# A change to a kernel

A Trainium2 kernel in raw Bass. Each change is traced through the code before it is run; then its result is given, and at the end why.

## The inputs

From the reference program:

~~~python
D_MODEL = 1024
BATCH = 1
SEQ = 1024
DEPTH = 2
N_MIXERS = 2
N_ATTN_LAYERS = (DEPTH + 1) // 2
N_MLSTM_LAYERS = DEPTH // 2
ATTN_HEADS = 16
ATTN_HEAD_DIM = D_MODEL // ATTN_HEADS
DILATION_PATTERNS = ((128, 1), (512, 4), (2048, 16))
N_GROUPS = len(DILATION_PATTERNS)
ATTN_GROUP_WIDTH = ATTN_HEADS * ATTN_HEAD_DIM
ATTN_IN_WIDTH = 3 * N_GROUPS * ATTN_GROUP_WIDTH
REL_BUCKETS = 32
REL_MAX_DISTANCE = 2048
MLSTM_HEADS = 4
MLSTM_V_DIM = D_MODEL // MLSTM_HEADS
MLSTM_QK_DIM = MLSTM_V_DIM // 2
MLSTM_CHUNK = 64
CONV_WIDTH = 4
MLSTM_QK_WIDTH = 2 * MLSTM_HEADS * MLSTM_QK_DIM
MLSTM_VW = MLSTM_HEADS * MLSTM_V_DIM
MLSTM_IN_WIDTH = MLSTM_QK_WIDTH + MLSTM_VW + D_MODEL + 2 * MLSTM_HEADS
D_FF = 4 * D_MODEL
EPS = 1e-6
kernel_name = "hybrid_dilated_attn_mlstm_trunk"
_drawn_inputs = setup_inputs
def setup_inputs(seed: int = 0) -> dict:
    key = jax.random.key(seed)
    ks = jax.random.split(key, 20)
    f32 = jnp.float32
    res_scale = (2.0 * DEPTH) ** -0.5
    nrm = lambda k, shape, sc: jax.random.normal(k, shape, f32) * sc
    f_bias = jnp.linspace(3.0, 6.0, MLSTM_HEADS, dtype=f32)
    gate_bias = jnp.concatenate([
        nrm(ks[9], (N_MLSTM_LAYERS, MLSTM_HEADS), 0.1),
        f_bias[None] + nrm(ks[10], (N_MLSTM_LAYERS, MLSTM_HEADS), 0.1)], axis=-1)
    return {
        "x": nrm(ks[0], (BATCH, SEQ, D_MODEL), 1.0),
        "mixer_norm": 1.0 + nrm(ks[1], (DEPTH, D_MODEL), 0.02),
        "mlp_norm": 1.0 + nrm(ks[2], (DEPTH, D_MODEL), 0.02),
        "rel_bias": nrm(ks[3], (REL_BUCKETS, N_GROUPS, ATTN_HEADS), 0.5),
        "attn_w_in": nrm(ks[4], (N_ATTN_LAYERS, D_MODEL, ATTN_IN_WIDTH), D_MODEL ** -0.5),
        "attn_q_gain": 1.0 + nrm(ks[5], (N_ATTN_LAYERS, N_GROUPS, ATTN_HEAD_DIM), 0.02),
        "attn_k_gain": 1.0 + nrm(ks[6], (N_ATTN_LAYERS, N_GROUPS, ATTN_HEAD_DIM), 0.02),
        "attn_w_out": nrm(ks[7], (N_ATTN_LAYERS, ATTN_GROUP_WIDTH, D_MODEL), ATTN_GROUP_WIDTH ** -0.5 * res_scale),
        "mlstm_w_in": nrm(ks[8], (N_MLSTM_LAYERS, D_MODEL, MLSTM_IN_WIDTH), D_MODEL ** -0.5),
        "mlstm_gate_bias": gate_bias,
        "mlstm_conv_w": nrm(ks[11], (N_MLSTM_LAYERS, CONV_WIDTH, MLSTM_QK_WIDTH), CONV_WIDTH ** -0.5),
        "mlstm_conv_b": nrm(ks[12], (N_MLSTM_LAYERS, MLSTM_QK_WIDTH), 0.02),
        "mlstm_out_gain": 1.0 + nrm(ks[13], (N_MLSTM_LAYERS, MLSTM_HEADS, MLSTM_V_DIM), 0.02),
        "mlstm_w_out": nrm(ks[14], (N_MLSTM_LAYERS, MLSTM_VW, D_MODEL), MLSTM_VW ** -0.5 * res_scale),
        "mlp_w_in": nrm(ks[15], (DEPTH, D_MODEL, D_FF), D_MODEL ** -0.5),
        "mlp_w_out": nrm(ks[16], (DEPTH, D_FF, D_MODEL), D_FF ** -0.5 * res_scale),
    }
def setup_inputs(seed=0):
    import zlib
    import numpy as np
    out = dict(_drawn_inputs(seed))
    spreads = {}
    factors = {'mixer_norm': 7.587,
     'mlp_norm': 3.364,
     'attn_q_gain': 8.0,
     'attn_k_gain': 8.0,
     'mlstm_conv_b': 200.0,
     'mlstm_out_gain': 186.36}
    for name, (base, spread) in spreads.items():
        noise = np.random.default_rng([zlib.crc32(name.encode()), seed]).standard_normal(out[name].shape)
        drawn = base * np.exp(spread * noise) if base else spread * noise
        out[name] = __import__('jax').numpy.asarray(drawn.astype(out[name].dtype))
    for name, factor in factors.items():
        out[name] = (out[name] * factor).astype(out[name].dtype)
    return out
~~~

## The kernel

This version passes the check below. Parts that the changes do not touch are left out, as marked.

~~~python
import math
from contextlib import ExitStack, contextmanager
import numpy as np
import concourse.bass as bass
from concourse import mybir
F32 = mybir.dt.float32
F32R = mybir.dt.float32r
ALU = mybir.AluOpType
ACT = mybir.ActivationFunctionType
AX = mybir.AxisListType
P = 128
DM = 1024
SEQ = 1024
KT = DM // P
TT = SEQ // P
HALF = 512
# ... lines 17 to 19 left out
HEADS = 16
HD = DM // HEADS
PAIRS = HEADS // 2
SECTIONS = PAIRS * NG
# ... lines 24 to 48 left out
def split_matmul(pe, out, a_hi, a_lo, b_hi, b_lo, first, last):
    pe.matmul(out, a_hi, b_hi, start=first, stop=False)
    pe.matmul(out, a_hi, b_lo, start=False, stop=False)
    return pe.matmul(out, a_lo, b_hi, start=False, stop=last)
# ... lines 53 to 87 left out
    for st in range(LAST_SUPER + 1):
        for j in range(TT):
            step(st, j)
class AttentionBuffers:
    def __init__(self, nc, ctx):
# ... lines 93 to 97 left out
        self.prob = sb("prob", [P, 2, 2, 2 * P])
        self.x_tiles = [b[:, i, :] for b in (self.v_raw, self.o_g0, self.w_bc) for i in range(2)]
        self.x_tiles += [self.o_g2[:, 0, :], self.prob[:].rearrange("p a h k -> p (a h k)")]
def attention_phase(nc, ones, ident, buffers, total, norm_gain, hT_hi, hT_lo, x_dram, rel_bias, onehot, wqkv, q_gain, k_gain,
                    bias_dram, yT_dram):
    with ExitStack() as ctx:
        sb = lambda n, s, d=F32: ctx.enter_context(nc.sbuf_tensor(n, s, d))
        ps = lambda n, s: ctx.enter_context(nc.psum_tensor(n, s, F32))
# ... lines 106 to 111 left out
        qk_hi = sb("qk_hi", [P, 2, 2, SEQ], F32R)
        qk_lo = sb("qk_lo", [P, 2, 2, SEQ], F32R)
# ... lines 114 to 133 left out
        neg_max = sb("neg_max", [P, 2, 2 * TT])
        stat_rows = sb("stat_rows", [4 * TT, P])
        w_bc, prob = buffers.w_bc, buffers.prob
        v_raw = buffers.v_raw[:].rearrange("p s (u c) -> p s u c", c=P)
        o_raw = [buffers.o_g0, total[:].rearrange("p (o t) -> p o t", o=1), buffers.o_g2]
        v_out = sb("v_out", [P, 2, P])
        x_tiles = buffers.x_tiles
        squares = [total[:]] + [shared[k % 2][:].rearrange("p g x -> p (g x)")[:, 0:SEQ] for k in range(1, KT)]
        compact = sb("compact", [64, NG, 2, 2, 16])
        top = sb("top", [64, 2, 16])
        diff = sb("diff", [64, NG, 2, 16])
        grown = sb("grown", [64, NG, 2, 16])
        part = sb("part", [64, NG, 2, 16])
        den = sb("den", [64, 2, 16])
        share = sb("share", [64, NG, 2, 16])
        ps_qk = [ps(f"ps_qk{i}", [P, HALF]) for i in range(2)]
        ps_t = ps("ps_t", [P, HALF])
        ps_s = [ps(f"ps_s{h}", [P, HALF]) for h in range(2)]
        ps_p = ps("ps_p", [P, HALF])
        ps_o = ps("ps_o", [P, HALF])
        ps_bias = [ps_p, ps_o, ps_s[0]]
        ps_mean = ps_s[1]
        stat_dram = nc.dram_tensor("stat_dram", [NG, 2, 2, SEQ], F32, kind="Internal").ap()
        v_dram = nc.dram_tensor("v_dram", [2, SEQ, P], F32, kind="Internal").ap()
        share_dram = nc.dram_tensor("share_dram", [NG, 2, SEQ], F32, kind="Internal").ap()
        raw_in = [sem(f"raw_in{i}") for i in range(4)]
        gains_in = sem("gains_in")
        bias_in = [sem(f"bias_in{g}") for g in range(NG)]
        w_hi_done, w_lo_done = sem("w_hi_done"), sem("w_lo_done")
        qk_mm, turned = sem("qk_mm"), sem("turned")
        scored, p_turned, pv_done = sem("scored"), sem("p_turned"), sem("pv_done")
        squared, reduced, rs_done, qkn_done = sem("squared"), sem("reduced"), sem("rs_done"), sem("qkn_done")
        var_done = sem("var_done")
        turn_hi, turn_lo = sem("turn_hi"), sem("turn_lo")
        v_kept, v_stored, v_in = sem("v_kept"), [sem(f"v_stored{i}") for i in range(2)], [sem(f"v_in{i}") for i in range(2)]
        v_hi_done, v_lo_done = sem("v_hi_done"), sem("v_lo_done")
        maxed, neg_done, exp_done = sem("maxed"), sem("neg_done"), sem("exp_done")
        p_hi_done, p_lo_done, o_done = sem("p_hi_done"), sem("p_lo_done"), sem("o_done")
        rows_done, rows_out = sem("rows_done"), sem("rows_out")
        compact_in = [sem(f"compact_in{g}") for g in range(2)]
        merge, diff_done, grown_done, share_done = sem("merge"), sem("diff_done"), sem("grown_done"), sem("share_done")
        share_out, wbc_in = sem("share_out"), [sem(f"wbc_in{i}") for i in range(2)]
        y_step, y_out = sem("y_step"), sem("y_out")
        set_done, half_set = sem("set_done"), sem("half_set")
        x_in, norm_in = [sem(f"x_in{k}") for k in range(KT)], sem("norm_in")
        h_hi_done, h_lo_done = sem("h_hi_done"), sem("h_lo_done")
        even_squared, odd_squared, summed = sem("even_squared"), sem("odd_squared"), sem("summed")
        mean_mm, mean_done, root_done = sem("mean_mm"), sem("mean_done"), sem("root_done")
        rel_in, hot_in, filled, zeroed, unit_set = sem("rel_in"), sem("hot_in"), sem("filled"), sem("zeroed"), sem("unit_set")
        bias_mm, bias_copied, bias_out = sem("bias_mm"), sem("bias_copied"), sem("bias_out")
        block = ctx.enter_context(nc.Block())
        def has_unit(st, j, back):
            return TT <= TT * st + j - back < TT * (SECTIONS + 1)
        def unit(st, j, back):
            sec, u = divmod(TT * (st - 1) + j - back, TT)
            return sec, u
        def v_loads(sec):
            return 64 * (sec // NG) + (16, 32, 64)[sec % NG]
        def unit_order(sec, half):
            rows = v_dram[sec % 2, half * HALF:(half + 1) * HALF]
            if sec % NG == 0:
                return [(v_raw[:, sec % 2, 4 * half:4 * half + 4, :], rows.rearrange("(u p) c -> p u c", p=P))]
            if sec % NG == 1:
                dest = v_raw[:, sec % 2].rearrange("p (r n) c -> p r n c", n=2)[:, :, half, :]
                return [(dest, rows.rearrange("(i r) c -> i r c", r=4))]
            src = rows.rearrange("(i u b) c -> b i u c", b=2, u=TT)
            return [(v_raw[64 * b + 32 * half:64 * b + 32 * half + 32, sec % 2], src[b]) for b in range(2)]
        def halves_needed(sec, u):
            if sec % NG == 0:
                return {0: [0], 4: [1]}.get(u, [])
            if sec % NG == 1:
                return {0: [0], 1: [1]}.get(u, [])
# ... lines 206 to 211 stand in the diff
            for n in range(TT):
                sp.dma_start(x_tiles[n], x_dram[n * P:(n + 1) * P, :]).then_inc(x_in[n], 16)
                if n >= 4:
                    sp.wait_ge(w_lo_done, n - 3)
                sp.dma_start(raw[:, n % 4], wqkv[n]).then_inc(raw_in[n % 4], 16)
            sp.dma_start(gains[0:HD, 0, :], q_gain).then_inc(gains_in, 16)
            sp.dma_start(gains[HD:P, 0, :], q_gain).then_inc(gains_in, 16)
            sp.dma_start(gains[0:HD, 1, :], k_gain).then_inc(gains_in, 16)
            sp.dma_start(gains[HD:P, 1, :], k_gain).then_inc(gains_in, 16)
            for n in range(TT, TT + 4):
                sp.wait_ge(w_lo_done, n - 3)
                sp.dma_start(raw[:, n % 4], wqkv[n]).then_inc(raw_in[n % 4], 16)
            sp.dma_start(rel[0:REL_BUCKETS, :], rel_bias.rearrange("b g h -> b (g h)")).then_inc(rel_in, 16)
            sp.wait_ge(summed, KT - 1)
            sp.dma_start(hot, onehot.rearrange("g b x -> b g x")).then_inc(hot_in, 16)
            def step(st, j):
                N = st
                T = TT * N + j
                if 1 <= T <= TT * SECTIONS:
                    sec, t = divmod(T - 1, TT)
                    if sec >= 2 and t == 0:
                        for half in range(2):
                            sp.wait_ge(v_in[half], v_loads(sec - 2))
                    sp.wait_ge(v_kept, T)
                    sp.dma_start(v_dram[sec % 2, t * P:(t + 1) * P, :], v_out[:, t % 2, :]).then_inc(v_stored[t % 2], 16)
                    if t % 4 == 3:
                        if sec == 0:
                            sp.wait_ge(h_lo_done, KT)
                            sp.wait_ge(summed, KT - 1)
                        if sec >= 2:
                            sp.wait_ge(v_lo_done, TT * (sec - 1))
                        for slot in range(2):
                            sp.wait_ge(v_stored[slot], 16 * (T // 2))
                        for dest, src in unit_order(sec, t // 4):
                            sp.dma_start(dest, src).then_inc(v_in[t // 4], 16)
                if TT * st + j + 12 < TT * SECTIONS:
                    sp.wait_ge(w_lo_done, T + 9)
                    sp.dma_start(raw[:, j % 4], wqkv[T + 12]).then_inc(raw_in[j % 4], 16)
                if st == 0 and j == 4:
                    sp.wait_ge(bias_copied, NG)
                    sp.dma_start(bias_dram.rearrange("g h x -> h g x"), vec).then_inc(bias_out, 16)
                if j == (2 if st else 6) and st < SECTIONS:
                    g, pair = st % NG, st // NG
                    if st == 0:
                        sp.wait_ge(bias_out, 16)
                    if st >= NG:
                        sp.wait_ge(neg_done, TT * N - 2 * TT)
                    base = (g * HEADS + 2 * pair) * BIAS_LEN
                    if g < 2:
                        sp.dma_start(bias[g][:], bass.AP(bias_dram.tensor, base, [[1, P], [BIAS_LEN, 2], [1, 2 * P]]))\
                            .then_inc(bias_in[g], 16)
                    else:
                        sp.dma_start(bias[g][0:64], bass.AP(bias_dram.tensor, base, [[1, 64], [BIAS_LEN, 2], [1, P]]))\
                            .then_inc(bias_in[g], 16)
                        sp.dma_start(bias[g][64:P, :, 0:64],
                                     bass.AP(bias_dram.tensor, base + 64, [[1, 64], [BIAS_LEN, 2], [1, 64]]))\
                            .then_inc(bias_in[g], 16)
                if j == 2 and 2 <= st <= SECTIONS + 1 and (st - 2) % NG < 2:
                    g, pair = (st - 2) % NG, (st - 2) // NG
                    rows = 2 * pair + g + 1
                    sp.wait_ge(rows_done, rows)
                    sp.dma_start(stat_dram[g].rearrange("s h (u q) -> (s h u) q", q=P), stat_rows[:]).then_inc(rows_out, 16)
                    sp.wait_ge(rows_out, 16 * rows)
                    for s in range(2):
                        for h in range(2):
                            src = stat_dram[g, s, h]
                            if g == 0:
                                sp.dma_start(compact[:, g, s, h, :], src.rearrange("(p c) -> p c", c=16))\
                                    .then_inc(compact_in[g], 16)
                            else:
                                sp.dma_start(compact[:, g, s, h, :].rearrange("p (r c) -> p r c", r=4),
                                             src.rearrange("(r p c) -> p r c", r=4, c=4)).then_inc(compact_in[g], 16)
# ... lines 284 to 305 left out
        @block.tensor
        def _(pe):
            def step(st, j):
                N = st
                T = TT * N + j
                U = T - TT
                par = st % 2
                def products(ks):
                    if st >= SECTIONS:
                        return
                    if T >= 2 and ks[0] == 0:
                        pe.wait_ge(qkn_done, T - 1)
                        pe.wait_ge(v_kept, T - 1)
                    for k in ks:
                        if T == 0:
                            pe.wait_ge(h_lo_done, k + 1)
                        if j == 0:
                            pe.wait_ge(w_hi_done, TT * N + k + 1)
                            pe.wait_ge(w_lo_done, TT * N + k + 1)
                        mm = split_matmul(pe, ps_qk[j % 2][:, 0:W3],
                                          hT_hi[:, k, j * P:(j + 1) * P], hT_lo[:, k, j * P:(j + 1) * P],
                                          w_hi[:, par, k, :], w_lo[:, par, k, :], k == 0, k == KT - 1)
                    if ks[-1] == KT - 1:
                        mm.then_inc(qk_mm, 1)
                def turn_tiles():
                    rows = j == 1 and 2 <= st <= SECTIONS and (st - 2) % NG < 2
                    tile = 1 <= T <= TT * SECTIONS
                    if not (rows or tile):
                        return
                    if T >= 2:
                        pe.wait_ge(turn_hi, T - 1)
                        pe.wait_ge(turn_lo, T - 1)
                    if tile:
                        if T == 1:
                            pe.wait_ge(unit_set, 2)
                        pe.wait_ge(qkn_done, T)
                        for a in range(2):
                            mm = pe.transpose(ps_t[:, a * P:(a + 1) * P], qkn[:, (j - 1) % 2, a * P:(a + 1) * P], ident[:])
                    if rows:
                        pe.wait_ge(exp_done, U - 1)
                        pe.wait_ge(neg_done, U - 1)
                        mm = pe.transpose(ps_t[0:4 * TT, 3 * P:4 * P], stat[:, (st - 2) % 2, :], ident[:])
                    mm.then_inc(turned, 1)
                def weigh_values():
                    if has_unit(st, j, 2):
                        sec, u = unit(st, j, 2)
                        g = sec % NG
                        whole = TT * sec + u
                        pe.wait_ge(p_hi_done, U - 1)
                        pe.wait_ge(p_lo_done, U - 1)
                        pe.wait_ge(v_hi_done, U - 1)
                        pe.wait_ge(v_lo_done, U - 1)
                        if has_unit(st, j, 3):
                            pe.wait_ge(o_done, U - 2)
                        first = 0 if has_prev(g, u) else 1
                        for b in range(first, 2):
                            slot = (whole - 1 + b) % 3
                            mm = split_matmul(pe, ps_o[:, 0:2 * P], v_hi[:, slot, :], v_lo[:, slot, :],
                                              pT_hi[:, b, :], pT_lo[:, b, :], b == first, b == 1)
                        mm.then_inc(pv_done, 1)
                def turn_probabilities():
                    if has_unit(st, j, 1):
                        sec, u = unit(st, j, 1)
                        g = sec % NG
                        pe.wait_ge(exp_done, U)
                        if has_unit(st, j, 2):
                            pe.wait_ge(p_hi_done, U - 1)
                            pe.wait_ge(p_lo_done, U - 1)
                        for h in range(2):
                            for b in range(0 if has_prev(g, u) else 1, 2):
                                c = (2 * b + h) * P
# ... lines 377 to 399 stand in the diff
                    products(range(KT // 2, KT))
                    turn_tiles()
                elif j == 0 and st >= 1:
                    products(range(KT // 2))
                    turn_tiles()
                    products(range(KT // 2, KT))
                else:
                    products(range(KT))
                    turn_tiles()
                if T == 2:
                    bias_rows()
                weigh_values()
                if j == 0:
                    turn_probabilities()
                    scores()
                else:
                    scores()
                    turn_probabilities()
            def means():
                pe.wait_ge(summed, KT - 1)
                pe.wait_ge(unit_set, 1)
                for t in range(TT):
                    mm = pe.matmul(ps_mean[:, t:t + 1], total[:, t * P:(t + 1) * P], ones[:, 0:1], start=True, stop=True)
                mm.then_inc(mean_mm, 1)
            def bias_rows():
                pe.wait_ge(rel_in, 16)
                pe.wait_ge(hot_in, 16)
                pe.wait_ge(filled, 1)
                for g in range(NG):
                    pe.matmul(ps_bias[g][0:HEADS, 0:BIAS_LEN], rel[:, g * HEADS:(g + 1) * HEADS], hot[:, g, :],
                              start=True, stop=True).then_inc(bias_mm, 1)
            run_supersteps(step)
        @block.scalar
        def _(act):
            def hi_part(n, slot, par, k):
                act.copy(w_hi[:, par, k, :], raw[:, slot, :]).then_inc(w_hi_done, 1)
            act.wait_ge(norm_in, 16)
            for k in range(KT):
                act.wait_ge(x_in[k], 16)
                act.activation(hT_hi[:, k, :], x_tiles[k], ACT.Copy, scale=norm_g[:, k:k + 1]).then_inc(h_hi_done, 1)
                act.wait_ge(raw_in[k % 4], 16 * (k // 4 + 1))
                hi_part(k, k % 4, 0, k)
                if k % 2 == 0:
                    if k >= 3:
                        act.wait_ge(summed, k - 2)
                    act.activation(squares[k], x_tiles[k], ACT.Square).then_inc(even_squared, 1)
            act.wait_ge(set_done, 2)
            def step(st, j):
                N = st
                T = TT * N + j
                U = T - TT
                par = st % 2
                def exponentials():
                    if has_unit(st, j, 1):
                        sec, u = unit(st, j, 1)
                        g, sp_ = sec % NG, sec % 2
                        act.wait_ge(neg_done, U)
                        if has_unit(st, j, 3):
# ... lines 458 to 464 stand in the diff
                def turned_tiles():
                    if 1 <= T <= TT * SECTIONS:
                        act.wait_ge(turned, T)
                        sec, t = divmod(T - 1, TT)
                        g = sec % NG
                        for a in range(2):
                            ins = act.activation(perm_dest(qk_hi[:, sec % 2, a, :], g, t * P, P),
                                                 perm_view(ps_t[:, a * P:(a + 1) * P], g, P), ACT.Copy,
                                                 scale=gains[:, a, g:g + 1])
                        ins.then_inc(turn_hi, 1)
                def outputs():
                    if has_unit(st, j, 2):
                        sec, u = unit(st, j, 2)
                        g = sec % NG
                        act.wait_ge(pv_done, U - 1)
                        if u == 0:
                            pair = sec // NG
                            if g == 0 and pair >= 2:
                                act.wait_ge(y_out, 16 * pair - 16)
                            if g >= 1 and pair >= 1:
                                act.wait_ge(y_step, 5 * pair - 5 + 2 * g)
                        ob = o_raw[g][:, (sec // NG) % 2 if g == 0 else 0, :]
                        act.copy(ob[0:HD, u * P:(u + 1) * P], ps_o[0:HD, 0:P])
                        act.copy(ob[HD:P, u * P:(u + 1) * P], ps_o[HD:P, P:2 * P]).then_inc(o_done, 1)
                def unit_values():
                    if has_unit(st, j, 1):
                        sec, u = unit(st, j, 1)
                        for half in halves_needed(sec, u):
                            act.wait_ge(v_in[half], v_loads(sec))
                        act.copy(v_hi[:, (U - 1) % 3, :], v_raw[:, sec % 2, u, :]).then_inc(v_hi_done, 1)
                def weights():
                    if st + 1 < SECTIONS:
                        if j == 0 and st >= 1:
                            act.wait_ge(qk_mm, TT * N)
                        act.wait_ge(raw_in[j % 4], 32 * N + 16 * (3 + j // 4))
                        hi_part(T, j % 4, (st + 1) % 2, j)
                def squares_and_values():
                    if st < SECTIONS:
                        act.wait_ge(qk_mm, T + 1)
                        if T >= 1:
                            act.wait_ge(reduced, T)
                        act.activation(sq[:], ps_qk[j % 2][:, 0:2 * P], ACT.Square).then_inc(squared, 1)
                        if T >= 2:
                            act.wait_ge(v_stored[j % 2], 16 * (T // 2))
                        if T == 0:
                            act.wait_ge(root_done, 1)
                        act.activation(v_out[:, j % 2, :], ps_qk[j % 2][:, 2 * P:W3], ACT.Copy, scale=r_col[:, j:j + 1])\
                            .then_inc(v_kept, 1)
                def turned_probabilities():
                    if has_unit(st, j, 1):
                        sec, u = unit(st, j, 1)
                        b0 = 0 if has_prev(sec % NG, u) else 1
                        act.wait_ge(p_turned, U)
                        act.copy(pT_hi[:, b0:2, :],
                                 ps_p[:].rearrange("p (b c) -> p b c", b=2)[:, b0:2, :]).then_inc(p_hi_done, 1)
                if st == 0:
                    weights()
                    squares_and_values()
                    turned_tiles()
                    return
                weights()
                exponentials()
                unit_values()
                if j == 3 and st >= 4 and (st - 4) % NG == 0:
                    act.wait_ge(diff_done, (st - 4) // NG + 1)
                    act.activation(grown[:], diff[:], ACT.Exp).then_inc(grown_done, 1)
                if j == 0:
                    turned_tiles()
                    squares_and_values()
                else:
                    squares_and_values()
                    turned_tiles()
                outputs()
                turned_probabilities()
            run_supersteps(step)
        @block.vector
        def _(dve):
            dve.memset(bias[2][64:P, :, 64:P], MASKED).then_inc(set_done, 1)
            dve.memset(rel[REL_BUCKETS:REL_BUCKETS + 1, :], MASKED).then_inc(filled, 1)
            def add_squares(k):
                if k % 2 == 0:
                    dve.wait_ge(even_squared, k // 2 + 1)
                else:
                    dve.wait_ge(odd_squared, k // 2 + 1)
                if k == 1:
                    dve.wait_ge(even_squared, 1)
                else:
                    dve.wait_ge(summed, k - 1)
                dve.tensor_tensor(total[:], total[:], squares[k], ALU.add).then_inc(summed, 1)
            dve.wait_ge(norm_in, 16)
            for k in range(KT):
                dve.wait_ge(h_hi_done, k + 1)
                dve.scalar_tensor_tensor(hT_lo[:, k, :], x_tiles[k], norm_g[:, k:k + 1], hT_hi[:, k, :].bitcast(F32),
                                         ALU.mult, ALU.subtract).then_inc(h_lo_done, 1)
                if k >= 2:
                    add_squares(k - 1)
            add_squares(KT - 1)
            dve.wait_ge(gains_in, 64)
            dve.tensor_scalar(gains[:, 0, :], gains[:, 0, :], HD ** -0.5, None, ALU.mult).then_inc(set_done, 1)
            def means():
                dve.wait_ge(mean_mm, 1)
                dve.tensor_scalar(mean[:], ps_mean[:, 0:TT], 1.0 / DM, EPS, ALU.mult, ALU.add).then_inc(mean_done, 1)
                dve.wait_ge(mean_done, 1)
                dve.tensor_scalar(eps_mean[:], mean[:], EPS, None, ALU.mult).then_inc(mean_done, 1)
                dve.wait_ge(mean_done, 2)
            def bias_rows():
                dve.wait_ge(bias_mm, NG)
                for g in range(NG):
                    dve.tensor_copy(vec[:, g, :], ps_bias[g][0:HEADS, 0:BIAS_LEN]).then_inc(bias_copied, 1)
            def step(st, j):
                N = st
                T = TT * N + j
                U = T - TT
                def maxima():
                    if has_unit(st, j, 1):
                        sec, u = unit(st, j, 1)
                        g, sp_ = sec % NG, sec % 2
                        n = 2 * P if has_prev(g, u) else P
# ... lines 583 to 594 stand in the diff
                        dve.tensor_scalar(neg_max[:, sp_, u:2 * TT:TT], stat[:, sp_, u:2 * TT:TT], -1.0, None,
                                          ALU.mult).then_inc(neg_done, 1)
                def turned_tiles():
                    if j == 1 and 2 <= st <= SECTIONS and (st - 2) % NG < 2:
                        if T <= TT * SECTIONS:
                            dve.wait_ge(turn_hi, T)
                        else:
                            dve.wait_ge(turned, T)
                        if st >= 3:
                            dve.wait_ge(rows_out, 16 * (2 * ((st - 2) // NG) + (st - 2) % NG))
                        dve.tensor_copy(stat_rows[:], ps_t[0:4 * TT, 3 * P:4 * P]).then_inc(rows_done, 1)
                    if 1 <= T <= TT * SECTIONS:
                        dve.wait_ge(turn_hi, T)
                        sec, t = divmod(T - 1, TT)
                        g = sec % NG
                        for a in range(2):
                            ins = dve.scalar_tensor_tensor(
                                perm_dest(qk_lo[:, sec % 2, a, :], g, t * P, P),
                                perm_view(ps_t[:, a * P:(a + 1) * P], g, P), gains[:, a, g:g + 1],
                                perm_dest(qk_hi[:, sec % 2, a, :].bitcast(F32), g, t * P, P), ALU.mult, ALU.subtract)
                        ins.then_inc(turn_lo, 1)
                def variances():
                    if st < SECTIONS:
                        dve.wait_ge(squared, T + 1)
                        if T >= 1:
                            dve.wait_ge(var_done, T)
                        dve.tensor_reduce(ss[:], sq[:].rearrange("p (h e) -> p h e", e=HD), AX.X, ALU.add)\
                            .then_inc(reduced, 1)
                        dve.wait_ge(reduced, T + 1)
                        if T >= 1:
                            dve.wait_ge(rs_done, T)
                        if T == 0:
                            means()
                        dve.scalar_tensor_tensor(var[:], ss[:], 1.0 / HD, eps_mean[:, j:j + 1].to_broadcast([P, 4]),
                                                 ALU.mult, ALU.add).then_inc(var_done, 1)
                def turned_probabilities():
                    if has_unit(st, j, 1):
                        sec, u = unit(st, j, 1)
                        b0 = 0 if has_prev(sec % NG, u) else 1
                        dve.wait_ge(p_hi_done, U)
                        dve.tensor_tensor(pT_lo[:, b0:2, :], ps_p[:].rearrange("p (b c) -> p b c", b=2)[:, b0:2, :],
                                          pT_hi[:, b0:2, :].bitcast(F32), ALU.subtract).then_inc(p_lo_done, 1)
                def normalise():
                    if st < SECTIONS:
                        dve.wait_ge(rs_done, T + 1)
                        dve.wait_ge(v_kept, T + 1)
                        if T >= 2:
                            dve.wait_ge(turned, T - 1)
                        dve.tensor_tensor(qkn[:, j % 2, :].rearrange("p (h e) -> p h e", e=HD),
                                          ps_qk[j % 2][:, 0:2 * P].rearrange("p (h e) -> p h e", e=HD),
                                          rs[:].rearrange("p (h o) -> p h o", o=1).to_broadcast([P, 4, HD]), ALU.mult)\
                            .then_inc(qkn_done, 1)
                if st == 0:
                    variances()
                    turned_tiles()
                    normalise()
                    if j == 3:
                        bias_rows()
                    return
                maxima()
                merge_step(st, j)
                if j == 0:
                    turned_tiles()
                    variances()
                else:
                    variances()
                    turned_tiles()
                normalise()
                turned_probabilities()
            def merge_step(st, j):
                if st >= 4 and (st - 4) % NG == 0:
                    pair = (st - 4) // NG
                    base = 10 * pair
                    if j == 1:
                        dve.wait_ge(exp_done, TT * st - TT)
# ... lines 670 to 726 left out
        def _(pool):
# ... lines 728 to 745 left out
            def step(st, j):
                N = st
                T = TT * N + j
                U = T - TT
# ... lines 750 to 752 left out
                if has_unit(st, j, 1):
                    sec, u = unit(st, j, 1)
                    slot = (U - 1) % 3
                    pool.wait_ge(v_hi_done, U)
# ... lines 757 to 767 left out
class WeightStream:
# ... lines 769 to 794 left out
    def block(self, n, k):
        cols = slice(k * P, (k + 1) * P)
        return self.hi[:, n % 2, cols], self.lo[:, n % 2, cols]
    def row(self, n, kk):
        cols = slice(kk * HALF, (kk + 1) * HALF)
        return self.hi[:, n % 2, cols], self.lo[:, n % 2, cols]
CONV = 4
# ... lines 802 to 808 left out
def half_cols(half):
    return slice(half * HALF, (half + 1) * HALF)
# ... lines 811 to 830 left out
def dense_block(nc, name, xT, total, rstd, ones, ident, hT_hi, hT_lo, hid, w_out, yT, yT_dram, y_gain, x_dram,
                w1, w2, mlp_gain, mixer_gain, vo_qk_pieces, make_mixer, out_dram):
    with ExitStack() as ctx:
# ... lines 834 to 892 left out
        ps = [ctx.enter_context(nc.psum_tensor(f"{name}_ps{i}", [P, HALF], F32)) for i in range(8)]
# ... lines 894 to 1032 left out
        def _(dve):
# ... lines 1034 to 1122 left out
            for n in range(QK_PIECES):
# ... lines 1124 to 1126 left out
                for half in range(2):
                    c0 = CONV - 1 + half * HALF
                    key = ("qk", n, half)
                    dve.wait_ge(product, produced(key))
                    dve.tensor_tensor(mix.padded[:, n % 2, c0:c0 + HALF], bank(key)[:], rstd[:, half_cols(half)], ALU.mult)\
# ... lines 1132 to 1160 left out
        def _(pe):
            def means(stage):
# ... lines 1163 to 1167 left out
                if stage == 1:
                    key = ("mean", 1, 2)
                    wait_bank(pe, key)
                    for t in range(TT):
                        mm = pe.matmul(bank(key)[:, t:t + 1], total[:, t * P:(t + 1) * P], ones[:, 0:1], start=True, stop=True)
                    mm.then_inc(product, 1)
            for n in range(KT):
                stream.ready(pe, n)
                for half in range(2):
                    key = ("out", n, half)
                    wait_bank(pe, key)
                    for k in range(KT):
# ... lines 1180 to 1182 left out
                        mm = split_matmul(pe, bank(key)[:], w_hi, w_lo, hid_hi[:, k, half_cols(half)], hid_lo[:, k, half_cols(half)],
                                          k == 0, k == KT - 1)
                    mm.then_inc(product, 1)
            for c in range(FCH):
                for q in range(2 * KT):
# ... lines 1188 to 1190 left out
                    for half in range(2):
                        key = ("mlp", c, q, half)
                        wait_bank(pe, key)
                        for k in range(KT):
# ... lines 1195 to 1199 left out
                            mm = split_matmul(pe, bank(key)[:], w_hi, w_lo, src_hi[:, k, half_cols(half)], src_lo[:, k, half_cols(half)],
                                              k == 0, k == KT - 1)
                        mm.then_inc(product, 1)
# ... lines 1203 to 1206 left out
            for n in range(QK_PIECES):
                stream.ready(pe, MIX0 + n)
                for half in range(2):
                    key = ("qk", n, half)
                    wait_bank(pe, key)
                    for k in range(KT):
# ... lines 1213 to 1215 left out
                        mm = split_matmul(pe, bank(key)[:], w_hi, w_lo, hT_hi[:, k, half_cols(half)], hT_lo[:, k, half_cols(half)],
                                          k == 0, k == KT - 1)
                    mm.then_inc(product, 1)
                if n == 0:
                    means(1)
                if n == 5:
                    pe.wait_ge(g_lo_done, 1)
                    for half in range(2):
                        key = ("gate", half)
                        wait_bank(pe, key)
                        for k in range(KT):
                            mm = split_matmul(pe, bank(key)[0:2 * MH, :], mix.g_hi[:, k, :], mix.g_lo[:, k, :],
                                              hT_hi[:, k, half_cols(half)], hT_lo[:, k, half_cols(half)], k == 0, k == KT - 1)
                        mm.then_inc(product, 1)
# ... lines 1230 to 1232 left out
            for t in range(TT):
                mm = pe.transpose(bank(turned)[:, t * 2 * MH:(t + 1) * 2 * MH], mix.gT[:, t * P:(t + 1) * P],
                                  ident[0:2 * MH, 0:2 * MH])
            mm.then_inc(product, 1)
            for n in range(VO_PIECES):
# ... lines 1238 to 1240 left out
                for kk in range(2):
                    k = 2 * (n % 4) + kk
                    w_hi, w_lo = stream.row(piece, kk)
                    for t in range(TT):
# ... lines 1245 to 1252 left out
                        cols = slice(t * P, (t + 1) * P)
                        mm = split_matmul(pe, ps[t][:], hT_hi[:, k, cols], hT_lo[:, k, cols], w_hi, w_lo, k == 0, k == KT - 1)
                        if k == KT - 1:
                            mm.then_inc(tile_mm, 1)
                if n % 4 != 3:
                    mm.then_inc(product, 1)
def mlstm_cell_phase(nc, ones, ident, gates, gate_bias, qk, v1, og_dram, yT):
    with ExitStack() as ctx:
        sb = lambda n, s, d=F32: ctx.enter_context(nc.sbuf_tensor(f"mc_{n}", s, d))
        psum = lambda n, s: ctx.enter_context(nc.psum_tensor(f"mc_{n}", s, F32))
# ... lines 1263 to 1286 left out
        W = sb("W", [P, MH, P])
# ... lines 1288 to 1299 left out
        ps_s = psum("ps_s", [P, HALF])
# ... lines 1301 to 1310 left out
        E_done, scored, k_turned, W_done, W_turned = sem("E_done"), sem("scored"), sem("k_turned"), sem("W_done"), sem("W_turned")
# ... lines 1312 to 1352 left out
        def _(act):
            act.wait_ge(prep, 2)
            act.activation(size[:], size[:], ACT.Exp, scale=-1.0).then_inc(lut, 1)
# ... lines 1356 to 1359 left out
            act.activation(inter[:], inter[:], ACT.Exp).then_inc(exps, 1)
            act.activation(floor[:], floor[:], ACT.Exp, scale=-1.0).then_inc(exps, 1)
            act.activation(decay[:], decay[:], ACT.Exp).then_inc(exps, 1)
            act.activation(key_w[:], key_w[:], ACT.Exp).then_inc(exps, 1)
            def key_weights(c):
# ... lines 1365 to 1368 left out
                for h in range(MH):
                    act.activation(E[:, c % 2, h, :], a_row[:, c, h, :], ACT.Exp, bias=neg_A[:, c, h:h + 1])\
# ... lines 1371 to 1409 left out
        def _(dve):
            def rows(c):
# ... lines 1412 to 1431 left out
            dve.tensor_copy(flat(b_sum), ps_s[:, 0:CH])
# ... lines 1433 to 1437 left out
            for c in range(CHUNKS):
                rows(c)
# ... lines 1440 to 1460 left out
            def weigh_scores(c):
                dve.wait_ge(scored, c + 1)
# ... lines 1463 to 1465 left out
                dve.tensor_tensor(W[:], ps_s[:].rearrange("p (h s) -> p h s", h=MH), E[:, c % 2], ALU.mult).then_inc(W_done, 1)
# ... lines 1467 to 1531 left out
        def _(pe):
            pe.wait_ge(prep, 4)
            pe.wait_ge(built, 7)
            pe.matmul(ps_s[:, 0:CH], upto[:], flat(log_f), start=True, stop=True).then_inc(cums, 1)
# ... lines 1536 to 1544 left out
            def scores(c):
                cols = slice(c * P, (c + 1) * P)
                if c >= 1:
                    pe.wait_ge(W_done, c)
                for h in range(MH):
                    mm = pe.matmul(ps_s[:, h * P:(h + 1) * P], qk[:, h, cols], qk[:, MH + h, cols], start=True, stop=True)
                mm.then_inc(scored, 1)
                if c >= 1:
                    pe.wait_ge(kw_done, c)
                for h in range(MH):
                    mm = pe.transpose(ps_k[:, h * P:(h + 1) * P], qk[:, MH + h, cols], ident[:])
                mm.then_inc(k_turned, 1)
            def turn_weights(c):
# ... lines 1558 to 1562 left out
                for h in range(MH):
                    mm = pe.transpose(ps_w[:, h * P:(h + 1) * P], W[:, h, :], ident[:])
                mm.then_inc(W_turned, 1)
# ... lines 1566 to 1581 left out
            def turn_y(c, part):
# ... lines 1583 to 1586 left out
                for j in range(4):
                    f = 4 * part + j
                    mm = pe.transpose(ps_w[:, j * P:(j + 1) * P], y[:, f * P:(f + 1) * P], ident[:])
                mm.then_inc(y_turned, 1)
# ... lines 1591 to 1607 left out
def trunk(nc, xT_in, mixer_gain, mlp_gain, rel_bias, onehot, wqkv, q_gain, k_gain, attn_wo, qk_pieces, vo_pieces,
# ... lines 1609 to 1612 left out
    with ExitStack() as ctx:
        ones = ctx.enter_context(nc.sbuf_tensor("ones", [P, P], F32))
        ident = ctx.enter_context(nc.sbuf_tensor("ident", [P, P], F32))
        ctx.enter_context(nc.sbuf_tensor("line_pad", [P, LINE_PAD], F32, side="right"))
        total = ctx.enter_context(nc.sbuf_tensor("total", [P, SEQ], F32, side="right"))
        with ExitStack() as first:
            buffers = AttentionBuffers(nc, first)
            hT_hi, hT_lo = first.enter_context(split_hidden(nc, "attn"))
# ... lines 1621 to 1623 left out
        with ExitStack() as cell:
            gates = cell.enter_context(nc.sbuf_tensor("mlstm_gates", [P, TT, 2 * MH], F32))
            with ExitStack() as dense:
                rstd = dense.enter_context(nc.sbuf_tensor("first_rstd", [P, SEQ], F32, side="right"))
                hT_lo = dense.enter_context(nc.sbuf_tensor("first_hT_lo", [P, KT, SEQ], F32R, side="right"))
                hT_hi = dense.enter_context(nc.sbuf_tensor("first_hT_hi", [P, KT, SEQ], F32R, side="right"))
                with ExitStack() as early:
                    hid = hidden_buffers(nc, early, "first")
                qk = cell.enter_context(nc.sbuf_tensor("mlstm_qk", [P, QK_PIECES, SEQ], F32))
                v1 = cell.enter_context(nc.sbuf_tensor("mlstm_v1", [P, TT, MH, VW], F32))
                make_mixer = lambda inner: Mixer(nc, inner, qk, v1, gates, og_dram, gate_w, conv_w, conv_b)
                dense_block(nc, "first", xT, total, rstd, ones, ident, hT_hi, hT_lo, hid, attn_wo, None, yT_dram, None, xT_in,
# ... lines 1636 to 1641 left out
        hT_lo = ctx.enter_context(nc.sbuf_tensor("second_hT_lo", [P, KT, SEQ], F32R, side="right"))
        hT_hi = ctx.enter_context(nc.sbuf_tensor("second_hT_hi", [P, KT, SEQ], F32R, side="right"))
# ... lines 1644 to 1686 left out
~~~

## The check

Each version is built for the chip and then run in the instruction-level simulator with its race detector on. The run must end, and the outputs must be finite and agree with the reference within bounds. A version can fail by a data race, a semaphore race, a deadlock, NaN or inf, wrong values, a read of memory that it has not written, or a refusal by the build. The simulator fills memory that was never written with NaN and refuses most reads of bytes that still belong to an earlier tile.

## Change 1, to the kernel above

~~~diff
--- before.py
+++ after.py
@@ -206,6 +206,9 @@
             return [0, 1] if u == 0 else []
         def has_prev(g, u):
             return u > 0 if g == 0 else (u % 2 == 1 if g == 1 else False)
+        def unit_scores(h, g, u):
+            c0 = 2 * P * (u % 2)
+            return ps_s[h][:, c0 + (0 if has_prev(g, u) else P):c0 + 2 * P]
         @block.sync
         def _(sp):
             sp.dma_start(norm_g[:], norm_gain).then_inc(norm_in, 16)
@@ -377,23 +380,23 @@
                                 mm = pe.transpose(ps_p[:, c:c + P], prob[:, u % 2, h, b * P:(b + 1) * P], ident[:])
                         mm.then_inc(p_turned, 1)
                 def scores():
-                    if has_unit(st, j, 0):
-                        sec, u = unit(st, j, 0)
+                    if j % 2 == 0 and has_unit(st, j, 0):
+                        sec, first = unit(st, j, 0)
                         g, sp_ = sec % NG, sec % 2
                         if j == 0:
                             pe.wait_ge(turn_hi, T)
                             pe.wait_ge(turn_lo, T)
                         if has_unit(st, j, 1):
                             pe.wait_ge(exp_done, U)
-                        k0 = (u - 1) * P if has_prev(g, u) else u * P
-                        c0 = 0 if has_prev(g, u) else P
-                        for h in range(2):
-                            rows = slice(HD * h, HD * h + HD)
-                            mm = split_matmul(pe, ps_s[h][:, c0:2 * P],
-                                              qk_hi[rows, sp_, 0, u * P:(u + 1) * P], qk_lo[rows, sp_, 0, u * P:(u + 1) * P],
-                                              qk_hi[rows, sp_, 1, k0:(u + 1) * P], qk_lo[rows, sp_, 1, k0:(u + 1) * P],
-                                              True, True)
-                        mm.then_inc(scored, 1)
+                        for u in (first, first + 1):
+                            k0 = (u - 1) * P if has_prev(g, u) else u * P
+                            for h in range(2):
+                                rows = slice(HD * h, HD * h + HD)
+                                mm = split_matmul(pe, unit_scores(h, g, u),
+                                                  qk_hi[rows, sp_, 0, u * P:(u + 1) * P], qk_lo[rows, sp_, 0, u * P:(u + 1) * P],
+                                                  qk_hi[rows, sp_, 1, k0:(u + 1) * P], qk_lo[rows, sp_, 1, k0:(u + 1) * P],
+                                                  True, True)
+                            mm.then_inc(scored, 1)
                 if T == 1:
                     products(range(KT // 2))
                     means()
@@ -458,7 +461,7 @@
                             act.wait_ge(p_turned, U - 2)
                         c0 = 0 if has_prev(g, u) else P
                         for h in range(2):
-                            a = act.activation(prob[:, u % 2, h, c0:2 * P], ps_s[h][:, c0:2 * P], ACT.Exp,
+                            a = act.activation(prob[:, u % 2, h, c0:2 * P], unit_scores(h, g, u), ACT.Exp,
                                                bias=neg_max[:, sp_, h * TT + u:h * TT + u + 1],
                                                accum_out=stat[:, sp_, (2 + h) * TT + u:(2 + h) * TT + u + 1])
                         a.then_inc(exp_done, 1)
@@ -583,12 +586,14 @@
                         if u == 0:
                             per = 16 if g < 2 else 32
                             dve.wait_ge(bias_in[g], per * (sec // NG) + per)
-                        dve.wait_ge(scored, U)
+                        dve.wait_ge(scored, U + 1 - u % 2)
+                        if u % 2 == 1:
+                            dve.wait_ge(exp_done, U - 1)
                         dve.memset(held[:], 0.0)
                         for h in range(2):
                             width = 2 * P if g < 2 else P
                             rev = bass.AP(bias[g][:].tensor, h * width + n - 1, [[2 * width, P], [-1, n]])
-                            s = ps_s[h][:, 2 * P - n:2 * P]
+                            s = unit_scores(h, g, u)
                             dve.tensor_tensor_reduce(s, s, rev, 1.0, -3.0e38, ALU.add, ALU.max,
                                                      stat[:, sp_, h * TT + u:h * TT + u + 1]).then_inc(maxed, 1)
                         dve.wait_ge(maxed, 2 * U)
~~~

### Trace

1. Hunks in order.
 - `unit_scores(h, g, u)` is new. It picks columns `c0 = 256*(u%2)` of bank `ps_s[h]`, starting at +0 or +128 and ending at `c0+256`.
 - PE `scores()` now runs only at even j and scores units `first` and `first+1`, with one `scored` increment each.
 - ACT's exp reads `unit_scores` instead of `ps_s[h][:, c0:2*P]`.
 - DVE `maxima()` waits `scored >= U+1-u%2`. For odd u it also waits `exp_done >= U-1`, and it works on `unit_scores`.

2. Shapes. For g=0, u=3, has_prev is true, so the slice is 256:512, width 256. The keys are `k0=256` to 512, width 256, `n=2*P`, and the exp destination is `0:256`. For g=0, u=0 the slice is 128:256, width 128, with `n=P` and prob `128:256`. For g=2, u=5 the slice is 384:512, width 128. The largest column is 512, exactly one 2 KiB bank of fp32. `ps_s` and `has_prev` are both in scope, and the removed `c0` in scores has no remaining use there. ACT keeps its own `c0`. All widths agree.

3. Is the set of units still complete? A step has U = T-8. T=8 scores units 0 and 1, T=10 scores 2 and 3, and the last, T=8*SECTIONS+6, scores 8*SECTIONS-2 and 8*SECTIONS-1. Since TT is 8, `first` is even and `first+1` stays in the same section. No unit is lost or duplicated, and `scored` reaches the same total.

4. Does unit first+1 read q/k that is not yet written? At j=0 PE waits `turn_hi` and `turn_lo` at T=8(sec+1), which covers all eight tiles of section sec. Later pairs in the section follow on the same queue. The early score of unit 1 at T=8 therefore reads tiles 0 and 1, both covered. For the permuted groups the whole section is present too.

5. Can q/k be overwritten too early? Slot `sec % 2` is next written by `turned_tiles` at T=8(sec+2)+1. By then ACT has passed `neg_done` for every unit of sec, and DVE reached that only after `scored`. Scoring moved earlier, so this distance grew.

6. Written bits. The second unit's `start=True` clears the bits of the whole bank for the quadrants written, which includes the first unit's half. Would the first unit's sums be damaged? Its three matmuls are all issued before the second unit's first matmul to that bank, and the Trainium skill's PSUM page says only bits are cleared while data stays readable. MATMULs start and complete in program order. No later matmul accumulates onto the first half, so its data stands.

7. Row tiles. h=0 uses rows 0 to 63 and always bank `ps_s[0]`; h=1 uses rows 64 to 127 and always `ps_s[1]`. Two row tiles never meet in one bank, even with two units back to back.

8. Bank conflict PE against DVE. For an even unit, say unit 0 at T=9, U=1: the wait is `scored >= 2`, so PE has finished both halves before DVE touches either. For unit 1 at T=10, U=2: `scored >= 2` holds, and PE at T=10 writes units 2 and 3 only after `exp_done >= 2`, which follows DVE's unit 1 through `neg_done`.

9. Bank conflict DVE against ACT. For unit 1, DVE writes columns 384:512 or 256:512 in place while ACT could be reading unit 0 in the same bank. The added `exp_done >= U-1 = 1` means unit 0's exp has completed for both heads, since `a.then_inc` sits on the h=1 activation on a FIFO engine, and ACT reads `ps_s` only in those. ACT's exp of unit 1 waits `neg_done >= 2`, issued after DVE's `maxed` wait. For the following even unit 2, DVE waits `scored >= 4`, and PE produced it after `exp_done >= 2`. A middle trip, U=14 (unit 13, u=5): DVE waits `scored >= 14` and `exp_done >= 13`; the same chain holds.

10. PE against ACT. A pair is written after `exp_done >= U`, counting every earlier unit including the odd one of the previous pair. At T=8 no earlier exp exists, hence no wait. Earlier tenants of these banks are `ps_mean` and `ps_bias[2]`. DVE reads them at T=0's `variances` and at j=3, before its `turn_lo` number 8, which PE waits for.

11. Deadlock, even step T=10, U=2. PE needs `exp_done` 2. ACT needs `neg_done` 2, and DVE needs `scored` 2 (PE at T=8) and `exp_done` 1 (ACT at T=9). ACT's T=9 exp needs `neg_done` 1 from DVE at T=9, which needs `scored` 2 from T=8. DVE's own T=9 `turned_probabilities` already waits `p_hi_done` 1, which ACT issues after that exp, so the new wait adds no edge that could form a cycle.

12. Deadlock, j=0, T=16, U=8. PE runs `turn_probabilities` with `exp_done` 8. DVE maxima takes unit 7 with `scored` 8, given by PE at T=14, and `exp_done` 7 from T=15. Then PE scores units 8 and 9 after `turn_hi` 16. DVE at T=17 waits `scored` 10, which that supplies. Last: T=8*SECTIONS+8 needs `scored` 8*SECTIONS, given at +6. Every wait is reachable.

13. Do waits dropped on odd steps protect something? PE loses `exp_done >= U` inside scores, yet odd-step `turn_probabilities` waits the same value. `pT_lo` reuse goes through `p_hi_done` after ACT's `pv_done` wait, and `prob` slots through `p_turned`. Neither rested on `scored`. The hidden pool and merge lines cannot be checked for uses of `scored`.

14. Operands. The DVE reduce still takes one PSUM tensor and one SBUF tensor, writes fp32 to PSUM, and starts 4-byte aligned. ACT reads fp32 PSUM. The matmul destination stays in one bank.

15. Weighing. The riskiest new access is DVE's in-place write of the odd half while ACT may read the even half; `dve.wait_ge(exp_done, U - 1)` closes it, and `scored >= U+1` for even units closes the PE side. No fault was found, so the forecast is a pass.

Verdict before the run: it passes the check (chance of passing: 93 in 100).

### Result

The version passed the check. It also gave the right result on a Trainium2 chip.

## Why change 1 passed

A near version failed with a data race:

~~~text
PsumBankConflict: PSUM bank conflict (core 0): DVE READ(ps_s0) and the earlier PE WRITE(ps_s0) both use PSUM bank 3, partitions 0-31, and nothing orders them: the earlier instruction is PE instruction #252 and engine DVE is only synchronized with PE instructions through #249.
Prior Instruction I-1686 :  PE Matmult out=[dt.float32@ps_s0_set+256:[[512, 128], [1, 256]]] in=[dt.float32r@qk_hi_set+1024:[[4096, 64], [1, 256]], dt.float32r@qk_lo_set+128:[[4096, 64], [1, 128]]] start_tensor_calc=False stop_tensor_calc=True tile_size=(64, 128) tile_position=(0, 0) 
[cut]
~~~

From that version to this one:

~~~diff
--- before.py
+++ after.py
@@ -587,5 +587,7 @@
                             per = 16 if g < 2 else 32
                             dve.wait_ge(bias_in[g], per * (sec // NG) + per)
-                        dve.wait_ge(scored, U)
+                        dve.wait_ge(scored, U + 1 - u % 2)
+                        if u % 2 == 1:
+                            dve.wait_ge(exp_done, U - 1)
                         dve.memset(held[:], 0.0)
                         for h in range(2):
~~~

The weak spot is that a bank now holds two units. PE writes units `first` and `first+1` back to back into `ps_s[h]`, and DVE works in place on one half.

With `scored >= U`, DVE at U=1 starts unit 0 after the first increment, while PE writes unit 1 into the other half. The near run reports this. Its matmul writes `ps_s0_set+256`, 256 wide, with `qk_lo_set+128` and keys at `qk_hi_set+1024`. That is unit 1, head 0, last of three products, #252. DVE was ordered only through #249, likely unit 0's last matmul.

`dve.wait_ge(scored, U + 1 - u % 2)` asks for 2 at U=1, so both units are finished. At U=2 it again asks for 2. PE refills the bank only after `exp_done >= 2`.

The deciding rule is in the message and on the PSUM page: two engines may not use one bank and quadrant unordered, even at disjoint columns.

The other added line, `dve.wait_ge(exp_done, U - 1)`, keeps DVE's odd half off ACT's read of the even half. Dropping it alone was not run. The printed code already implies that order: DVE's previous step waits `p_hi_done`, which ACT raises after that exp. The near message names only PE against DVE.

The trace in hindsight. The forecast was right. Step 8 decided it: for unit 0 it requires `scored >= 2`, so PE has left both halves before DVE enters, which is exactly the pair the near run reports. Steps 9 and 15 credit the `exp_done` wait. That wait does cover the ACT read, though DVE's earlier `p_hi_done` wait, used in step 11 only against deadlock, already orders it. The pass settles in the simulator the doubt in step 13 about left-out pool and merge lines, and the chip run gave the right result with the two bank-wide `start=True` clears of step 6.

To carry over. When one producer step starts to fill two halves of a PSUM bank, check that the consumer of the first half waits for the second half's writes too, since the conflict goes by bank and quadrant, not by columns.
